# A change to a kernel

A Trainium2 kernel in raw Bass. Each change is traced through the code before it is run; then its result is given, and at the end why.

## The inputs

From the reference program:

~~~python
D_MODEL = 1024
BATCH = 1
SEQ = 256
DEPTH = 2
D_MIX = D_MODEL
HEAD_DIM = 64
A_HEADS = 6
A_DIM = A_HEADS * HEAD_DIM
IDX_HEADS = 4
IDX_DIM = 64
TOPK_MAX = 256
Q_BLOCK = 128
B_HEADS = 6
B_DK = 64
B_DV = 64
B_DIM = B_HEADS * B_DV
HGRN_CHUNK = 64
C_GROUPS = 4
C_DIM = D_MIX - A_DIM - B_DIM
C_GROUP_DIM = C_DIM // C_GROUPS
C_CHUNK = 128
ROPE_THETA = 10000.0
F_DENSE = 2816
N_EXPERTS = 8
TOP_K = 2
F_EXPERT = 3584
N_DENSE = (DEPTH + 1) // 2
N_MOE = DEPTH // 2
EPS = 1e-6
IN_WIDTHS = (A_DIM, HEAD_DIM, HEAD_DIM, IDX_HEADS * IDX_DIM, IDX_DIM, IDX_HEADS, B_HEADS * B_DK, B_HEADS * B_DK, B_HEADS * B_DV, B_HEADS * B_DV, 2 * C_DIM)
IN_DIM = sum(IN_WIDTHS)
NSA_HEADS = 6
NSA_KV_GROUPS = 2
NSA_REP = NSA_HEADS // NSA_KV_GROUPS
N_BRANCH = 3
CMP_LEN = 32
CMP_STRIDE = 16
CMP_HIDDEN = 2 * HEAD_DIM
SEL_BLOCK = 64
SEL_TOP_N = 16
WINDOW = 512
NSA_Q_BLOCK = 32
MLA_HEADS = 5
MLA_Q_RANK = 256
MLA_KV_RANK = 128
MLA_NOPE_DIM = 64
MLA_ROPE_DIM = 32
MLA_V_DIM = 64
def setup_inputs(seed=0):
    out = dict(first_inputs(seed))
    for name, value in second_inputs(seed + 1).items():
        if name != "x":
            out[name + "_2"] = value
    return out
def setup_inputs(seed=0):
    import zlib
    import numpy as np
    out = dict(_drawn_inputs(seed))
    spreads = {}
    factors = {'hgrn_out_norm': 5.238,
     'gmlp_vnorm_g': 7.005,
     'gmlp_vnorm_b': 5.12,
     'gmlp_b_s': 7.888,
     'ln1_gain_2': 2.981,
     'cmp_pos_k_2': 8.0,
     'cmp_pos_v_2': 11.847,
     'mla_q_norm_2': 8.0,
     'mla_kv_norm_2': 8.0,
     'ret_gn_gain_2': 6.437,
     'ln2_gain_2': 4.414}
    for name, (base, spread) in spreads.items():
        noise = np.random.default_rng([zlib.crc32(name.encode()), seed]).standard_normal(out[name].shape)
        drawn = base * np.exp(spread * noise) if base else spread * noise
        out[name] = __import__('jax').numpy.asarray(drawn.astype(out[name].dtype))
    for name, factor in factors.items():
        out[name] = (out[name] * factor).astype(out[name].dtype)
    return out
~~~

## The kernel

This version passes the check below. Parts that the changes do not touch are left out, as marked.

~~~python
from contextlib import ExitStack
import numpy as np
import concourse.bass as bass
from concourse import mybir
F32 = mybir.dt.float32
I32 = mybir.dt.int32
ALU = mybir.AluOpType
ACT = mybir.ActivationFunctionType
AX = mybir.AxisListType.X
P = 128
S = 256
D = 1024
KD = D // P
DEPTH = 2
HD = 64
# ... lines 16 to 19 left out
F_DENSE, F_EXPERT, D_FF, NE = 2816, 3584, 4096, 8
SLOTS, SLOT = 7, 4096
# ... lines 22 to 54 left out
    def rates(theta, dim, heads, at, width=P):
# ... lines 56 to 107 left out
def dense_ada(g):
# ... lines 109 to 114 stand in the diff
    for layer in range(DEPTH):
        out = before
        for i in IN1_ORDER:
            if i == 5:
                out += [("ada", 0, 4), ("ada", 0, 5)] * (layer == 0) + [("gmlp", layer)]
            out.append(("in1", layer, i))
# ... lines 121 to 123 left out
        if layer == 0:
            groups = ffn_groups(F_DENSE)
            for g in range(len(groups)):
                out += [("gate", g), ("up", g)]
                out += [("ada", *DENSE_ADA[n]) for n in dense_ada(g)]
                if g:
# ... lines 130 to 141 stand in the diff
        n = len(ffn_groups(D_FF))
        for g in range(n):
            after.append(("mup", layer, g))
            if g:
                after.append(("mdown", layer, g - 1))
        after.append(("mdown", layer, n - 1))
    assert len(experts) % SLOTS == 0
    return before, experts, after
BEFORE, EXPERTS, AFTER = stream_items()
# ... lines 151 to 170 left out
def program(nc, given, out, known, stop=None, dumps=None):
    count = Counts(known)
    up, at, now = count.up, count.at, count.now
    with ExitStack() as ctx:
        def sb(name, shape, dt=F32):
            return ctx.enter_context(nc.sbuf_tensor(name, shape, dt))
        def sem(name):
            return ctx.enter_context(nc.semaphore(name))
        ring = sb("ring", [P, SLOTS, SLOT])
# ... lines 180 to 183 left out
        hT = sb("hT", [P, KD, S])
# ... lines 185 to 192 left out
        acc = ctx.enter_context(nc.psum_tensor("acc", [P, 4, 512], F32))
        wrk = ctx.enter_context(nc.psum_tensor("wrk", [P, 4, 512], F32))
# ... lines 195 to 213 left out
        landed = [sem(f"landed{i}") for i in range(SLOTS)]
        freed_by_pe = sem("freed_by_pe")
        freed_by_dve = sem("freed_by_dve")
        pe_done, act_done = sem("pe_done"), sem("act_done")
        dve_done, pool_done = sem("dve_done"), sem("pool_done")
        ffn_up = sem("ffn_up")
        ffn_silu = sem("ffn_silu")
        ffn_act = sem("ffn_act")
        ffn_read = sem("ffn_read")
        picked = sem("picked")
        pick_turned = sem("pick_turned")
        pick_ready = sem("pick_ready")
        gathered = sem("gathered")
        tokens_ready = sem("tokens_ready")
        rows_ready = sem("rows_ready")
        scattered = sem("scattered")
# ... lines 230 to 252 stand in the diff
        for n, item in enumerate(BEFORE):
            note(n, item)
# ... lines 255 to 263 stand in the diff
        for i, item in enumerate(AFTER):
            note(FIRST_AFTER + i, item)
        def free_of(n):
            return free[n][0], free[n][1]
        def freeing(item):
            assert free[PLACE[item]][0] is freed_by_pe
            return free[PLACE[item]][1]
        def slot_of(item):
            return ring[:, PLACE[item] % SLOTS, :]
        def w_cols(item, width):
            return slot_of(item)[:, 0:KD * width].rearrange("p (k f) -> p k f", k=KD)
        def by_rows(w):
            return w.rearrange("(k p) f -> p k f", p=P)
# ... lines 277 to 336 left out
        for n, item in enumerate(BEFORE):
# ... lines 338 to 342 left out
        for i, item in enumerate(AFTER):
# ... lines 344 to 361 left out
        for half in range(2):
# ... lines 363 to 373 left out
        def body_sync(sp):
            sp.dma_start(const[:, FIRST], g["consts"][:, FIRST]).then_inc(c_landed, 16)
            sp.dma_start(c_rows[:, :], flat_rows(g["c"])).then_inc(c_landed, 16)
            sp.dma_start(xin, g["x"][0].rearrange("(t p) d -> p t d", p=P)).then_inc(x_landed, 16)
            for n, item in enumerate(BEFORE):
                if stop is not None and n >= stop[0]:
                    break
                if n >= SLOTS:
                    sp.wait_ge(*free_of(n - SLOTS))
                for place, src in loads(item):
# ... lines 384 to 399 stand in the diff
                sp.wait_ge(ordered, ORDERED)
                with sp.Fori(1, NE) as e:
                    which = sp.value_load(m_order[0:1, bass.ds(e, 1)], min_val=0, max_val=NE - 1)
                    for i, item in enumerate(EXPERTS):
                        n = FIRST_EXPERT + i
                        if i >= SLOTS:
                            s, v, d = free[n - SLOTS]
                            sp.wait_ge(s, e * d + v)
                        else:
                            s, v, d = free[n - SLOTS + len(EXPERTS)]
                            sp.wait_ge(s, e * d + (v - d))
# ... lines 411 to 418 left out
        ident, ones, headsum = K("ident"), K("ones"), K("headsum")
# ... lines 420 to 592 left out
        def norm_act(act, tag, x_ready, scale_of, shift_of, place=None, wait_scale=(), between=lambda: None):
# ... lines 594 to 615 left out
        def keep_busy_pe(pe, n, bank=acc):
# ... lines 617 to 783 left out
        Z = lambda o, *shape: carve(SCR, o, *shape)
# ... lines 785 to 899 left out
            dve.tensor_copy(b["place"], acc[b["p0"]:b["p0"] + HD, head % 2, 0:S]).then_inc(dve_done, up("dve", "head out", tag, head))
# ... lines 901 to 1274 left out
        def head_norm_dve(dve, l):
# ... lines 1276 to 1284 left out
            for lo, hi in ((0, 2), (2, 3)):
                n = (hi - lo) * S
                dve.tensor_tensor(mixT[:, 3 + lo:3 + hi, :], r_o[:, lo:hi, :], wrk[:, 1 + lo // 2, 0:n].rearrange("p (a t) -> p a t", t=S), ALU.mult)\
                   .then_inc(dve_done, up("dve", "b out", l) if lo else up("dve"))
        F_ACT = Z(0, 8, S)
# ... lines 1290 to 1295 stand in the diff
        def dense_items(g):
            return ("gate", g), ("up", g), ("down", g)
        def ffn_up_pe(pe, g, width, items, base, gbase, beside=lambda j: None):
            f, n = ffn_groups(width)[g]
            gate, up_ = items
            for j in range(n // P):
                i = base + 4 * g + j
                if i >= 3:
                    pe.wait_ge(ffn_act, i - 2)
# ... lines 1305 to 1600 left out
        LIGHT = HD
        HEAVY = NE // 2 - 1
        OVER = (P + 0.4) / HEAVY
        MIDDLE = LIGHT + HD // 2
        THIRTY = HD // 2
        all_routes = Z(9088, 4, NE + 1)
        in_routes = Z(9124, 6, NE + 1)
        in_gate, in_pos = in_routes[:, 0:2, :], in_routes[:, 2:4, :]
# ... lines 1609 to 1617 stand in the diff
        flat_acc = acc[:, :, :].rearrange("p b n -> p (b n)")
        def route_pe(pe):
            pe.wait_ge(*landing(("router",)))
            wr = slot_of(("router",))[:, 0:64].rearrange("p (k e) -> p k e", k=KD)
            for k in range(KD):
                pe.wait_ge(act_done, at("act", "h", ("ffn", 1), k))
                if k:
                    for t in range(2):
                        mm = pe.transpose(flat_acc[:, t * D + (k - 1) * P:t * D + k * P], hT[:, k - 1, t * P:(t + 1) * P], ident)
                    if k == 4:
                        mm.then_inc(pe_done, up("pe", "h half turned"))
# ... lines 1629 to 1662 left out
                dve.tensor_tensor(m_cmp[2 + t], m_cmp[2 + t], K("before").rearrange("p (a b) -> p a b", a=NE), ALU.mult)\
# ... lines 1664 to 1715 left out
            dve.tensor_tensor(o_same, o_same, K("before").rearrange("p (a b) -> p a b", a=NE), ALU.mult).then_inc(ordered, 1)
# ... lines 1717 to 1737 left out
        def by_count(eng, e, body):
            many = eng.value_load(m_many[0:1, bass.ds(e, 1)], min_val=0, max_val=1)
            with eng.If(many == 0):
                body(e, 1)
# ... lines 1742 to 1785 stand in the diff
                for k in range(KD):
                    for t in range(2):
                        mm = pe.matmul(wrkv[:, k, 0:width], m_h[:, t, k * P:(k + 1) * P], m_pick[:, t, 0:width],
# ... lines 1789 to 1796 stand in the diff
                pe.wait_ge(pick_ready, e + 1)
                pe.wait_ge(rows_ready, e + 1)
                for k in range(KD):
                    for b in range(blocks):
                        mm = pe.matmul(accv[:, k, :], m_rows[:, b, k * P:(k + 1) * P], m_wpickT[:, b, :],
                                       start=(b == 0), stop=(b == blocks - 1))
# ... lines 1803 to 1808 left out
            for k in JOINT_ORDER:
                mm = pe.matmul(accv[:, k, :], m_rows[:, 0, k * P:(k + 1) * P], m_wpickT[:, 0, :], start=True, stop=True)
# ... lines 1811 to 1829 stand in the diff
            with act.Fori(0, NE) as e:
                by_count(act, e, expert)
            act.wait_ge(share_added, NE + 1)
            act.activation(m_rows[:, 0, 0:1], m_rows[:, 0, 0:1], ACT.Copy).then_inc(last_rows, 1)
        def experts_any_dve(dve):
# ... lines 1835 to 1838 left out
                    dve.tensor_scalar(m_wpick[:, t, :], K("slot_ids"), pos_, gate_, ALU.is_equal, ALU.mult).then_inc(picked, 1)
# ... lines 1840 to 1850 stand in the diff
# ... lines 1851 to 1857 left out
            with dve.Fori(0, NE) as e:
# ... lines 1859 to 1865 stand in the diff
            return MOE + e * UP_TILES + i
        def light(e):
            return e % 2 == 1
        def middle(e):
            return not light(e) and e != 2
        def thin(e):
            return light(e) or middle(e)
        def room(e):
            return LIGHT if light(e) else MIDDLE if middle(e) else P
        def rows_at(e, half):
# ... lines 1876 to 1891 stand in the diff
# ... lines 1892 to 1894 left out
        def experts_few_pe(pe):
            def arrive(e, item):
# ... lines 1897 to 1980 stand in the diff
            def scatter_half(e, half):
                if thin(e):
                    for i in range(2):
                        for d in range(2):
                            rows, at_ = rows_at(e, d), (2 * half + i) * P
# ... lines 1986 to 1989 left out
                        for d in range(2) if middle(e) else ():
                            rows, at_ = quarter(2 * d + half), 512 + i * P
# ... lines 1992 to 2002 left out
            for e in range(NE):
# ... lines 2004 to 2006 left out
                if e:
                    pe.wait_ge(rows_ready, e)
# ... lines 2009 to 2011 left out
                up_(e, 1)
# ... lines 2013 to 2015 left out
                down_(e, 0)
# ... lines 2017 to 2025 stand in the diff
                for t in range(2):
                    mm = pe.transpose(acc[:, 2, t * P:(t + 1) * P], m_wpick[:, t, 0:P], ident)
                if middle(e):
                    pe.wait_ge(quarters_picked, 2 if e == 0 else e)
# ... lines 2030 to 2035 stand in the diff
                    turn_light(e, 3)
# ... lines 2037 to 2048 stand in the diff
# ... lines 2049 to 2053 left out
        def experts_few_act(act):
# ... lines 2055 to 2087 stand in the diff
            for e in range(NE):
                if thin(e):
                    slices(e)
                else:
# ... lines 2092 to 2098 stand in the diff
        def experts_few_dve(dve):
# ... lines 2100 to 2126 left out
            def after_slice(e, g):
                if g == 0 and e:
                    share(e, 0)
                if g == 1:
                    if e:
                        share(e, 1)
                    pick_weights(e)
                    dve.wait_ge(gathered, e + 1)
# ... lines 2135 to 2156 stand in the diff
                if thin(e):
# ... lines 2158 to 2341 left out
        STEPS = STEPS_FIRST + tuple(step for steps in BESIDE for step in steps)
# ... lines 2343 to 2543 left out
        def mlp_pe(pe, l):
            n = len(ffn_groups(D_FF))
            base = tile_base("mlp", l)
            for g_ in range(n + 1):
                if g_ < n:
# ... lines 2549 to 2551 left out
                    for j in range(4):
# ... lines 2553 to 2560 left out
                        mm.then_inc(ffn_up, 1)
                if g_ >= 1:
                    ffn_down_pe(pe, g_ - 1, D_FF, ("mdown", l, g_ - 1), base, 0, ("mlp", l))
        def mlp_dve(dve, l):
            base = tile_base("mlp", l)
            groups = ffn_groups(D_FF)
            for g_ in range(len(groups)):
                if g_ >= 2:
# ... lines 2569 to 2575 stand in the diff
            for m in range(KD):
                dve.wait_ge(*down_wait(("mlp", l), ("mdown", l, len(groups) - 1), m))
# ... lines 2578 to 2762 left out
    _, count = written(None, arrays, _bacc)
    nc, _ = written(count.names, arrays, _bacc)
    r = _run(nc, [{f"in_{name}_dram": a for name, a in arrays.items()}], core_ids=[0])
    return r.results[0]["out_0_dram"]
~~~

## The check

Each version is built for the chip and then run in the instruction-level simulator with its race detector on. The run must end, and the outputs must be finite and agree with the reference within bounds. A version can fail by a data race, a semaphore race, a deadlock, NaN or inf, wrong values, a read of memory that it has not written, or a refusal by the build. The simulator fills memory that was never written with NaN and refuses most reads of bytes that still belong to an earlier tile.

## Change 1, to the kernel above

~~~diff
--- before.py
+++ after.py
@@ -109,6 +109,9 @@
     return range(3 * g, min(3 * g + 3, len(DENSE_ADA)))
 def ffn_groups(width):
     return [(f, min(512, width - f)) for f in range(0, width, 512)]
+EXPERT_GROUPS = [(f, min(1024, F_EXPERT - f)) for f in range(0, F_EXPERT, 1024)]
+def expert_items(kind, g):
+    return [(kind, g, b) for b in range(EXPERT_GROUPS[g][1] // 512)]
 def stream_items():
     before = [("ada", 0, i) for i in range(4)]
     experts, after = [], []
@@ -130,12 +133,12 @@
                     out.append(("down", g - 1))
             out.append(("down", len(groups) - 1))
     before.append(("router",))
-    n = len(ffn_groups(F_EXPERT))
+    n = len(EXPERT_GROUPS)
     for g in range(n):
-        experts += [("egate", g), ("eup", g)]
+        experts += expert_items("egate", g) + expert_items("eup", g)
         if g:
-            experts.append(("edown", g - 1))
-    experts.append(("edown", n - 1))
+            experts += expert_items("edown", g - 1)
+    experts += expert_items("edown", n - 1)
     for layer in range(DEPTH):
         after += [("in2", layer, i) for i in range(3)] + [("cmp", layer)]
         after += [("in2", layer, i) for i in range(3, len(IN2))] + [("mla", layer), ("decay", layer)] + [("out2", layer, h) for h in range(2)]
@@ -230,23 +233,23 @@
         share_added = sem("share_added")
         ordered = sem("ordered")
         light_turned, light_ready = sem("light_turned"), sem("light_ready")
-        heavy_gate = sem("heavy_gate")
+        general_up = sem("general_up")
         first_picked = sem("first_picked")
         quarters_picked = sem("quarters_picked")
         last_rows, last_weights, last_share = sem("last_rows"), sem("last_weights"), sem("last_share")
         out_landed = sem("out_landed")
         free, counts = {}, {"pe": 0, "dve": 0, "up": 0}
-        UP_TILES = sum(n // P for _, n in ffn_groups(F_EXPERT))
-        FREED = sum(1 for i in EXPERTS if i[0] != "eup")
+        UP_TILES = F_EXPERT // P
+        FREED = len(EXPERTS)
         def note(n, item):
             kind = item[0]
             if kind == "decay" or (kind == "ada" and item[1:] >= (0, ADA_BY_PE)):
                 counts["dve"] += 1
                 free[n] = (freed_by_dve, counts["dve"], 0)
-            elif kind in ("up", "eup", "mup"):
-                width = {"up": F_DENSE, "eup": F_EXPERT, "mup": D_FF}[kind]
+            elif kind in ("up", "mup"):
+                width = {"up": F_DENSE, "mup": D_FF}[kind]
                 counts["up"] += ffn_groups(width)[item[-1]][1] // P
-                free[n] = (ffn_up, counts["up"], UP_TILES)
+                free[n] = (ffn_up, counts["up"], 0)
             else:
                 counts["pe"] += 1
                 free[n] = (freed_by_pe, counts["pe"], FREED)
@@ -255,9 +258,8 @@
         before_experts = dict(counts)
         for i, item in enumerate(EXPERTS):
             note(FIRST_EXPERT + i, item)
-        assert counts["pe"] - before_experts["pe"] == FREED and counts["up"] - before_experts["up"] == UP_TILES
+        assert counts["pe"] - before_experts["pe"] == FREED
         counts["pe"] += FREED * (NE - 1)
-        counts["up"] += UP_TILES * (NE - 1)
         for i in range(SLOTS):
             s_, v_, d_ = free[FIRST_EXPERT + len(EXPERTS) - SLOTS + i]
             free[FIRST_AFTER - SLOTS + i] = (s_, v_ + d_ * (NE - 1), 0)
@@ -384,16 +386,18 @@
                     sp.dma_start(place, src).then_inc(landed[n % SLOTS], 16)
             if stop is None:
                 sources = {"egate": g["moe_w_gate"], "eup": g["moe_w_up"], "edown": g["moe_w_down"]}
-                groups = ffn_groups(F_EXPERT)
                 def expert_load(item, n, which):
-                    f, w = groups[item[1]]
-                    src = sources[item[0]][0][which]
-                    if item[0] == "edown":
-                        sp.dma_start(ring[:, n % SLOTS, 0:w * KD].rearrange("p (j d) -> p j d", d=D),
-                                     src[f:f + w].rearrange("(j p) d -> p j d", p=P)).then_inc(landed[n % SLOTS], 16)
+                    kind, g_, b = item
+                    f, w = EXPERT_GROUPS[g_]
+                    src = sources[kind][0][which]
+                    if kind == "edown":
+                        f += 512 * b
+                        sp.dma_start(ring[:, n % SLOTS, :].rearrange("p (j d) -> p j d", d=D),
+                                     src[f:f + 512].rearrange("(j p) d -> p j d", p=P)).then_inc(landed[n % SLOTS], 16)
                     else:
-                        sp.dma_start(ring[:, n % SLOTS, 0:w * KD].rearrange("p (k f) -> p k f", k=KD),
-                                     by_rows(src)[:, :, f:f + w]).then_inc(landed[n % SLOTS], 16)
+                        ks = SLOT // w
+                        sp.dma_start(ring[:, n % SLOTS, :].rearrange("p (k f) -> p k f", k=ks),
+                                     by_rows(src)[:, ks * b:ks * b + ks, f:f + w]).then_inc(landed[n % SLOTS], 16)
                 for i, item in enumerate(EXPERTS):
                     sp.wait_ge(*free_of(FIRST_EXPERT + i - SLOTS))
                     expert_load(item, FIRST_EXPERT + i, 0)
@@ -1290,6 +1294,8 @@
         F_SIL = Z(2048, 4, S)
         def tile_base(kind, l):
             return {"dense": 0, "moe": F_DENSE // P, "mlp": F_DENSE // P + NE * UP_TILES + l * (D_FF // P)}[kind]
+        def up_base(l):
+            return F_DENSE // P + l * (D_FF // P)
         def group_base(kind, l):
             n_d, n_e, n_m = (len(ffn_groups(w)) for w in (F_DENSE, F_EXPERT, D_FF))
             return {"dense": 0, "moe": n_d, "mlp": n_d + NE * n_e + l * n_m}[kind]
@@ -1609,9 +1615,27 @@
         m_count, m_true, o_rank, o_over = Z(9178, NE), Z(9186, NE), Z(9194, NE), Z(9202, NE - 1)
         o_more, o_same, o_here = (Z(9210 + 64 * i, NE, NE) for i in range(3))
         o_part = Z(9402, 6, NE * NE).rearrange("p i (q e) -> p i q e", q=NE)
-        o_wide = Z(11322, NE)
-        M_SIL, M_ACT, M_TURNED = Z(0, 2, S + P), Z(768, 2, S + P), Z(1536, 2, S + P)
-        L_SIL, L_ACT, L_TURNED = Z(9786, 2, S), Z(10298, 2, S), Z(10810, 2, S)
+        o_wide = Z(11834, NE)
+        M_SIL, M_ACT, M_TURNED = Z(0, 768), Z(768, 768), Z(1536, 2, 768)
+        L_SIL, L_ACT, L_TURNED = Z(9786, 512), Z(10298, 512), Z(10810, 2, 512)
+        H_ACT, H_SIL = Z(0, 2, D), Z(2048, D)
+        E_ACT = [Z(0, 8, S), Z(9786, 8, S)]
+        GATE_AT, UP_AT = 0, 1024
+        flat_wrk = wrk[:, :, :].rearrange("p b n -> p (b n)")
+        def first_tile(g):
+            return 8 * g
+        def tiles_of(g):
+            return EXPERT_GROUPS[g][1] // P
+        def expert_cols(item):
+            w = EXPERT_GROUPS[item[1]][1]
+            return slot_of(item).rearrange("p (k f) -> p k f", k=SLOT // w)
+        def expert_rows(item):
+            return slot_of(item).rearrange("p (j d) -> p j d", d=D)
+        def item_ks(item):
+            n = SLOT // EXPERT_GROUPS[item[1]][1]
+            return [(n * item[2] + i, i) for i in range(n)]
+        def last_item(kind, g):
+            return expert_items(kind, g)[-1]
         y_sum = mixT
         MOE = tile_base("moe", 0)
         flat_mix = mixT[:, :, :].rearrange("p k t -> p (k t)")
@@ -1742,44 +1766,50 @@
             with eng.Else():
                 body(e, 2)
         def experts_any_pe(pe):
-            groups = ffn_groups(F_EXPERT)
+            n_groups = len(EXPERT_GROUPS)
             base = MOE
             def arrive(e, item):
                 n = PLACE[item]
                 mine = (n - FIRST_EXPERT) // SLOTS + 1
                 pe.wait_ge(landed[n % SLOTS], e * (16 * (len(EXPERTS) // SLOTS)) + (at_experts[n % SLOTS] + 16 * mine))
             def rise(e, g, width):
-                for j in range(4):
-                    i = base + 4 * g + j
-                    pe.wait_ge(ffn_act, e * UP_TILES + (i - 3))
-                    for item, lo in ((("egate", g), 0), (("eup", g), S)):
-                        if j == 0:
-                            arrive(e, item)
-                        w = w_cols(item, 512)
-                        for k in range(KD):
-                            mm = pe.matmul(wrk[:, j, lo:lo + width], w[:, k, j * P:(j + 1) * P], hT[:, k, 0:width],
-                                           start=(k == 0), stop=(k == KD - 1))
-                        if lo == 0 and j == 3:
-                            mm.then_inc(freed_by_pe, 1)
-                    mm.then_inc(ffn_up, 1)
+                for kind in ("egate", "eup"):
+                    for item in expert_items(kind, g):
+                        arrive(e, item)
+                for j in range(tiles_of(g)):
+                    i = first_tile(g) + j
+                    pe.wait_ge(ffn_act, e * UP_TILES + (base + i - 3))
+                    for kind, lo in (("egate", 0), ("eup", S)):
+                        for item in expert_items(kind, g):
+                            w = expert_cols(item)
+                            for k, at_ in item_ks(item):
+                                mm = pe.matmul(wrk[:, j % 4, lo:lo + width], w[:, at_, j * P:(j + 1) * P], hT[:, k, 0:width],
+                                               start=(k == 0), stop=(k == KD - 1))
+                        if kind == "eup":
+                            mm.then_inc(general_up, 1)
+                        elif j == tiles_of(g) - 1:
+                            mm.then_inc(freed_by_pe, len(expert_items(kind, g)))
+                pe.wait_ge(ffn_act, e * UP_TILES + (base + first_tile(g) + tiles_of(g)))
+                pe.transpose(wrk[:, 0, 0:P], ident, ident).then_inc(freed_by_pe, len(expert_items("eup", g)))
             def fall(e, g, blocks):
-                arrive(e, ("edown", g))
-                w = slot_of(("edown", g)).rearrange("p (j d) -> p j d", d=D)
-                pe.wait_ge(ffn_act, e * UP_TILES + (base + 4 * g + 4))
+                pe.wait_ge(ffn_act, e * UP_TILES + (base + first_tile(g) + tiles_of(g)))
                 if g == 0:
                     pe.wait_ge(share_added, e + 1)
-                if g == len(groups) - 1:
+                if g == n_groups - 1:
                     for b in range(blocks):
                         for t in range(2):
                             mm = pe.transpose(wrk[:, 3, b * S + t * P:b * S + (t + 1) * P], m_wpick[:, t, b * P:(b + 1) * P], ident)
                     mm.then_inc(pick_turned, 1)
-                for b in range(blocks):
-                    for n in range(2):
-                        for j in range(4):
-                            mm = pe.matmul(acc[:, 2 * b + n, :], F_ACT[:, 4 * (g % 2) + j, b * P:(b + 1) * P],
-                                           w[:, j, n * 512:(n + 1) * 512], start=(g == 0 and j == 0),
-                                           stop=(g == len(groups) - 1 and j == 3), skip_group_check=True)
-                mm.then_inc(freed_by_pe, 1)
+                for item in expert_items("edown", g):
+                    arrive(e, item)
+                    w = expert_rows(item)
+                    for b in range(blocks):
+                        for n in range(2):
+                            for j in range(4):
+                                mm = pe.matmul(acc[:, 2 * b + n, :], E_ACT[g % 2][:, 4 * item[2] + j, b * P:(b + 1) * P],
+                                               w[:, j, n * 512:(n + 1) * 512], start=(g == 0 and item[2] == 0 and j == 0),
+                                               stop=(g == n_groups - 1 and j == 3), skip_group_check=True)
+                    mm.then_inc(freed_by_pe, 1)
             def expert(e, blocks):
                 width = blocks * P
                 pe.wait_ge(picked, e * 4 + 4)
@@ -1789,8 +1819,8 @@
                                        start=(t == 0), stop=(t == 1))
                 mm.then_inc(gathered, 1)
                 pe.wait_ge(tokens_ready, e + 1)
-                for g in range(len(groups) + 1):
-                    if g < len(groups):
+                for g in range(n_groups + 1):
+                    if g < n_groups:
                         rise(e, g, width)
                     if g >= 1:
                         fall(e, g - 1, blocks)
@@ -1811,19 +1841,19 @@
                 if k % 2:
                     mm.then_inc(last_share, 1)
         def experts_any_act(act):
-            n = len(ffn_groups(F_EXPERT))
+            n = len(EXPERT_GROUPS)
             def expert(e, blocks):
                 width = blocks * P
                 act.wait_ge(gathered, e + 2)
                 act.activation(hT[:, :, 0:width], wrkv[:, :, 0:width], ACT.Copy).then_inc(tokens_ready, 1)
                 for i in range(UP_TILES):
-                    act.wait_ge(ffn_up, e * UP_TILES + (MOE + i + 1))
+                    act.wait_ge(general_up, e * UP_TILES + (i + 1))
                     act.wait_ge(ffn_act, e * UP_TILES + (MOE + i - 3))
                     act.activation(F_SIL[:, i % 4, 0:width], wrk[:, i % 4, 0:width], ACT.Silu).then_inc(ffn_silu, 1)
                 act.wait_ge(pick_turned, e + 1)
                 act.activation(m_wpickT[:, 0:blocks, :].rearrange("p b t -> p (b t)"), wrk[:, 3, 0:blocks * S], ACT.Copy)\
                    .then_inc(pick_ready, 1)
-                act.wait_ge(freed_by_pe, e * FREED + freeing(("edown", n - 1)))
+                act.wait_ge(freed_by_pe, e * FREED + freeing(last_item("edown", n - 1)))
                 act.activation(m_rows[:, 0:blocks, :].rearrange("p b d -> p (b d)"), flat_acc[:, 0:blocks * D], ACT.Copy)\
                    .then_inc(rows_ready, 1)
             act.wait_ge(ordered, ORDERED)
@@ -1840,11 +1870,11 @@
             def expert(e, blocks):
                 width = blocks * P
                 for i in range(UP_TILES):
-                    g, j = i // 4, i % 4
+                    g, j = i // 8, i % 8
                     if j == 0 and g >= 2:
-                        dve.wait_ge(freed_by_pe, e * FREED + freeing(("edown", g - 2)))
+                        dve.wait_ge(freed_by_pe, e * FREED + freeing(last_item("edown", g - 2)))
                     dve.wait_ge(ffn_silu, e * UP_TILES + (MOE + i + 1))
-                    dve.tensor_tensor(F_ACT[:, 4 * (g % 2) + j, 0:width], F_SIL[:, j, 0:width], wrk[:, j, S:S + width], ALU.mult)\
+                    dve.tensor_tensor(E_ACT[g % 2][:, j, 0:width], F_SIL[:, i % 4, 0:width], wrk[:, i % 4, S:S + width], ALU.mult)\
                        .then_inc(ffn_act, 1)
                 dve.wait_ge(pick_turned, e + 1)
                 pick(e + 1)
@@ -1859,7 +1889,7 @@
                 by_count(dve, e, expert)
             dve.wait_ge(share_added, NE + 1)
             dve.memset(m_wpickT[:, 0, :], 0.0).then_inc(last_weights, 1)
-        E_LAST = len(ffn_groups(F_EXPERT)) - 1
+        E_LAST = len(EXPERT_GROUPS) - 1
         moved = acc[:, 2:4, :].rearrange("p b (k t) -> p (b k) t", t=P)
         moved_out = acc[:, 2:4, :].rearrange("p b (h t) -> p (b h) t", t=S)
         def tile_of(e, i):
@@ -1876,16 +1906,16 @@
             return slice(half * LIGHT, half * LIGHT + LIGHT)
         def quarter(c):
             return slice(c * THIRTY, c * THIRTY + THIRTY)
-        def heavy_slice(e, g):
-            return (e - 2) * (E_LAST + 1) + g
-        def light_slice(e, g):
-            return (e if e < 2 else e - 1) * (E_LAST + 1) + g
-        def thin_width(e):
-            return S + P if middle(e) else S
-        def thin_tile(e, g, light_place, middle_place):
-            return (middle_place if middle(e) else light_place)[:, g % 2, :]
-        def slice_before(e, g):
-            return tile_of(e, max(0, 4 * g - 4))
+        def thin_slice(e, g):
+            return (e if e <= 2 else e - 1) * (E_LAST + 1) + g
+        def half_width(g):
+            return EXPERT_GROUPS[g][1] // 2
+        def quarter_width(g):
+            return EXPERT_GROUPS[g][1] // 4
+        def thin_width(e, g):
+            return half_width(g) + (quarter_width(g) if middle(e) else 0)
+        def expert_freed(e, kind, g):
+            return freed_by_pe, e * FREED + freeing(last_item(kind, g))
         def gather_pe(pe, e):
             for k in range(KD):
                 for t in range(2):
@@ -1897,84 +1927,102 @@
                 at_ = PLACE[item]
                 mine = (at_ - FIRST_EXPERT) // SLOTS + 1
                 pe.wait_ge(landed[at_ % SLOTS], e * (16 * (len(EXPERTS) // SLOTS)) + (at_experts[at_ % SLOTS] + 16 * mine))
+            def banks_read(e, g, kind):
+                if kind == "egate":
+                    pe.wait_ge(ffn_silu, tile_of(e, first_tile(g)))
+                else:
+                    pe.wait_ge(ffn_act, tile_of(e, first_tile(g)))
+                    if thin_slice(e, g):
+                        pe.wait_ge(light_ready, thin_slice(e, g))
             def rise(e, g):
-                for item, lo in ((("egate", g), 0), (("eup", g), S)):
-                    arrive(e, item)
-                    w = w_cols(item, 512)
-                    for j in range(4):
-                        if lo == 0:
-                            pe.wait_ge(ffn_act, tile_of(e, 4 * g + j) - 3)
+                for kind, lo in (("egate", GATE_AT), ("eup", UP_AT)):
+                    banks_read(e, g, kind)
+                    for item in expert_items(kind, g):
+                        arrive(e, item)
+                        w = expert_cols(item)
+                        for j in range(tiles_of(g)):
+                            for k, at_ in item_ks(item):
+                                mm = pe.matmul(flat_wrk[:, lo + j * P:lo + (j + 1) * P], w[:, at_, j * P:(j + 1) * P], hT[:, k, 0:P],
+                                               start=(k == 0 and j % 4 == 0), stop=(k == KD - 1), skip_group_check=True)
+                        mm.then_inc(freed_by_pe, 1)
+            def rise_light(e, g):
+                n2, n4 = half_width(g), quarter_width(g)
+                for kind, lo in (("egate", GATE_AT), ("eup", UP_AT)):
+                    banks_read(e, g, kind)
+                    for item in expert_items(kind, g):
+                        arrive(e, item)
+                        w = expert_cols(item)
+                        def halves():
+                            for k, at_ in item_ks(item):
+                                for h in range(2):
+                                    mm = pe.matmul(flat_wrk[h * HD:h * HD + HD, lo:lo + n2], hT[:, k, 0:HD], w[:, at_, h * n2:(h + 1) * n2],
+                                                   start=(k == 0), stop=(k == KD - 1), skip_group_check=True)
+                            return mm
+                        def quarters():
+                            for k, at_ in item_ks(item):
+                                for c in range(4):
+                                    mm = pe.matmul(flat_wrk[quarter(c), lo + n2:lo + n2 + n4], hT[:, k, LIGHT:MIDDLE],
+                                                   w[:, at_, c * n4:(c + 1) * n4], start=(k == 0 and n2 == 512), stop=(k == KD - 1),
+                                                   skip_group_check=True)
+                            return mm
+                        if not middle(e):
+                            mm = halves()
+                        elif item[2] == 0:
+                            halves()
+                            mm = quarters()
                         else:
-                            pe.wait_ge(ffn_silu, tile_of(e, 4 * g + j) + 1)
-                        for k in range(KD):
-                            mm = pe.matmul(wrk[:, j, lo:lo + P], w[:, k, j * P:(j + 1) * P], hT[:, k, 0:P],
-                                           start=(k == 0), stop=(k == KD - 1))
-                        if lo:
-                            mm.then_inc(ffn_up, 1)
-                        elif j == 3:
-                            mm.then_inc(freed_by_pe, 1)
-                        else:
-                            mm.then_inc(heavy_gate, 1)
-            def rise_light(e, g):
-                pe.wait_ge(ffn_act, slice_before(e, g))
-                for item, bank in ((("egate", g), 2 * (g % 2)), (("eup", g), 2 * (g % 2) + 1)):
-                    arrive(e, item)
-                    w = w_cols(item, 512)
-                    for k in range(KD):
-                        for half in range(2):
-                            mm = pe.matmul(wrk[half * HD:half * HD + HD, bank, 0:S], hT[:, k, 0:HD], w[:, k, half * S:half * S + S],
-                                           start=(k == 0), stop=(k == KD - 1), skip_group_check=True)
-                            if item[0] == "eup" and k >= KD - 2 and not middle(e):
-                                mm.then_inc(ffn_up, 1)
-                    if middle(e):
-                        for k in range(KD):
-                            for c in range(4):
-                                mm = pe.matmul(wrk[quarter(c), bank, S:S + P], hT[:, k, LIGHT:MIDDLE], w[:, k, c * P:(c + 1) * P],
-                                               start=False, stop=(k == KD - 1), skip_group_check=True)
-                                if item[0] == "eup" and k == KD - 1:
-                                    mm.then_inc(ffn_up, 1)
-                    if item[0] == "egate":
+                            quarters()
+                            mm = halves()
                         mm.then_inc(freed_by_pe, 1)
             def turn_light(e, g):
-                pe.wait_ge(ffn_act, tile_of(e, 4 * g + 4))
-                if middle(e):
-                    for c in range(3):
-                        mm = pe.transpose(wrk[:, 2 * (g % 2), c * P:(c + 1) * P], M_ACT[:, g % 2, c * P:(c + 1) * P], ident)
-                    mm.then_inc(light_turned, 1)
-                    return
-                if g:
-                    pe.wait_ge(light_ready, light_slice(e, g))
-                else:
-                    pe.wait_ge(rows_ready, e)
-                for c in range(2):
-                    mm = pe.transpose(acc[:, 1, c * P:(c + 1) * P], L_ACT[:, g % 2, c * P:(c + 1) * P], ident)
+                pe.wait_ge(ffn_act, tile_of(e, first_tile(g) + tiles_of(g)))
+                held = M_ACT if middle(e) else L_ACT
+                for c in range(thin_width(e, g) // P):
+                    mm = pe.transpose(flat_wrk[:, UP_AT + c * P:UP_AT + (c + 1) * P], held[:, c * P:(c + 1) * P], ident)
                 mm.then_inc(light_turned, 1)
             def fall(e, g):
-                arrive(e, ("edown", g))
-                w = slot_of(("edown", g)).rearrange("p (j d) -> p j d", d=D)
-                pe.wait_ge(ffn_act, tile_of(e, 4 * g + 4))
-                for h in range(2):
-                    for j in range(4):
-                        mm = pe.matmul(acc[:, h, :], F_ACT[:, 4 * (g % 2) + j, 0:P], w[:, j, h * 512:(h + 1) * 512],
-                                       start=(g == 0 and j == 0), stop=(g == E_LAST and j == 3), skip_group_check=True)
-                mm.then_inc(freed_by_pe, 1)
+                pe.wait_ge(ffn_act, tile_of(e, first_tile(g) + tiles_of(g)))
+                for item in expert_items("edown", g):
+                    arrive(e, item)
+                    w = expert_rows(item)
+                    for h in range(2):
+                        for j in range(4):
+                            at_ = (4 * item[2] + j) * P
+                            mm = pe.matmul(acc[:, h, :], H_ACT[:, g % 2, at_:at_ + P], w[:, j, h * 512:(h + 1) * 512],
+                                           start=(g == 0 and item[2] == 0 and j == 0), stop=(g == E_LAST and j == 3), skip_group_check=True)
+                    mm.then_inc(freed_by_pe, 1)
             def fall_light(e, g):
-                arrive(e, ("edown", g))
-                w = slot_of(("edown", g)).rearrange("p (j d) -> p j d", d=D)
-                pe.wait_ge(light_ready, light_slice(e, g) + 1)
-                turned = thin_tile(e, g, L_TURNED, M_TURNED)
-                for j in range(4):
-                    at_ = (j % 2) * P + (j // 2) * HD
-                    for h in range(2):
-                        mm = pe.matmul(acc[h * HD:h * HD + HD, 0, :], turned[:, at_:at_ + HD], w[:, j, h * 512:(h + 1) * 512],
-                                       start=(g == 0 and j == 0), stop=(g == E_LAST and j == 3), skip_group_check=True)
-                if middle(e):
-                    for j in range(4):
-                        at_ = S + j * THIRTY
-                        for c in range(4):
-                            mm = pe.matmul(acc[quarter(c), 1, 0:S], turned[:, at_:at_ + THIRTY], w[:, j, c * S:(c + 1) * S],
-                                           start=(g == 0 and j == 0), stop=(g == E_LAST and j == 3), skip_group_check=True)
-                mm.then_inc(freed_by_pe, 1)
+                pe.wait_ge(light_ready, thin_slice(e, g) + 1)
+                turned = (M_TURNED if middle(e) else L_TURNED)[:, g % 2, :]
+                per_half, per_quarter = half_width(g) // P, quarter_width(g) // P
+                for item in expert_items("edown", g):
+                    arrive(e, item)
+                    w = expert_rows(item)
+                    def halves():
+                        for j in range(4):
+                            n = 4 * item[2] + j
+                            at_ = (n % per_half) * P + (n // per_half) * HD
+                            for h in range(2):
+                                mm = pe.matmul(acc[h * HD:h * HD + HD, 0, :], turned[:, at_:at_ + HD], w[:, j, h * 512:(h + 1) * 512],
+                                               start=(g == 0 and n == 0), stop=(g == E_LAST and j == 3), skip_group_check=True)
+                        return mm
+                    def quarters():
+                        for j in range(4):
+                            n = 4 * item[2] + j
+                            at_ = half_width(g) + (n % per_quarter) * P + (n // per_quarter) * THIRTY
+                            for c in range(4):
+                                mm = pe.matmul(acc[quarter(c), 1, 0:S], turned[:, at_:at_ + THIRTY], w[:, j, c * S:(c + 1) * S],
+                                               start=(g == 0 and n == 0), stop=(g == E_LAST and j == 3), skip_group_check=True)
+                        return mm
+                    if not middle(e):
+                        mm = halves()
+                    elif item[2] == 0:
+                        halves()
+                        mm = quarters()
+                    else:
+                        quarters()
+                        mm = halves()
+                    mm.then_inc(freed_by_pe, 1)
             def gather(e):
                 pe.wait_ge(picked, 4 * e)
                 gather_pe(pe, e)
@@ -2017,9 +2065,6 @@
                 if thin(e):
                     turn_light(e, 1)
                 up_(e, 2)
-                down_(e, 1)
-                if thin(e):
-                    turn_light(e, 2)
                 if e:
                     pe.wait_ge(share_added, 2 * e)
                 pe.wait_ge(picked, 4 * e + 2)
@@ -2030,6 +2075,9 @@
                     for t in range(2):
                         mm = pe.transpose(acc[:, 2, S + t * P:S + (t + 1) * P], m_wpick[:, t, P:S], ident)
                 mm.then_inc(pick_turned, 1)
+                down_(e, 1)
+                if thin(e):
+                    turn_light(e, 2)
                 up_(e, 3)
                 down_(e, 2)
                 if thin(e):
@@ -2037,12 +2085,7 @@
                 if e + 1 < NE:
                     pe.wait_ge(pick_ready, e + 1)
                     gather(e + 1)
-                for g in range(4, E_LAST + 1):
-                    up_(e, g)
-                    down_(e, g - 1)
-                    if thin(e):
-                        turn_light(e, g)
-                down_(e, E_LAST)
+                down_(e, 3)
             pe.wait_ge(last_rows, 1)
             pe.wait_ge(last_weights, 1)
             for i in range(4):
@@ -2055,33 +2098,30 @@
             def tokens(e):
                 act.wait_ge(gathered, e + 1)
                 if e:
-                    act.wait_ge(ffn_up, tile_of(e, 0))
+                    act.wait_ge(*expert_freed(e - 1, "eup", E_LAST))
                 act.activation(hT[:, :, 0:room(e)], moved[:, :, 0:room(e)], ACT.Copy).then_inc(tokens_ready, 1)
             def weights(e):
                 act.wait_ge(pick_turned, e + 1)
                 blocks = 2 if middle(e) else 1
                 act.activation(m_wpickT[:, 0:blocks, :].rearrange("p b t -> p (b t)"), acc[:, 2, 0:blocks * S], ACT.Copy)\
                    .then_inc(*((pick_ready, 1) if e + 1 < NE else (last_weights, 1)))
+            def gates(e, g, place, width):
+                act.wait_ge(*expert_freed(e, "egate", g))
+                act.wait_ge(ffn_act, tile_of(e, first_tile(g)))
+                act.activation(place[:, 0:width], flat_wrk[:, GATE_AT:GATE_AT + width], ACT.Silu).then_inc(ffn_silu, tiles_of(g))
             def tiles(e):
-                for i in range(UP_TILES):
-                    if i == 12:
+                for g in range(E_LAST + 1):
+                    gates(e, g, H_SIL, EXPERT_GROUPS[g][1])
+                    if g == 2:
                         weights(e)
-                    g, j = i // 4, i % 4
-                    if j == 3:
-                        act.wait_ge(freed_by_pe, e * FREED + freeing(("egate", g)))
-                    else:
-                        act.wait_ge(heavy_gate, 3 * heavy_slice(e, g) + j + 1)
-                    act.wait_ge(ffn_act, tile_of(e, i - 3))
-                    act.activation(F_SIL[:, i % 4, 0:P], wrk[:, i % 4, 0:P], ACT.Silu).then_inc(ffn_silu, 1)
             def slices(e):
                 for g in range(E_LAST + 1):
-                    act.wait_ge(freed_by_pe, e * FREED + freeing(("egate", g)))
-                    act.wait_ge(ffn_act, slice_before(e, g))
-                    act.activation(thin_tile(e, g, L_SIL, M_SIL), wrk[:, 2 * (g % 2), 0:thin_width(e)], ACT.Silu).then_inc(ffn_silu, 4)
-                    act.wait_ge(light_turned, light_slice(e, g) + 1)
+                    gates(e, g, M_SIL if middle(e) else L_SIL, thin_width(e, g))
+                    act.wait_ge(light_turned, thin_slice(e, g) + 1)
                     if g >= 2:
-                        act.wait_ge(freed_by_pe, e * FREED + freeing(("edown", g - 2)))
-                    act.activation(thin_tile(e, g, L_TURNED, M_TURNED), wrk[:, 2 * (g % 2), 0:S + P] if middle(e) else acc[:, 1, 0:S], ACT.Copy).then_inc(light_ready, 1)
+                        act.wait_ge(*expert_freed(e, "edown", g - 2))
+                    turned, n = (M_TURNED if middle(e) else L_TURNED), thin_width(e, g)
+                    act.activation(turned[:, g % 2, 0:n], flat_wrk[:, UP_AT:UP_AT + n], ACT.Copy).then_inc(light_ready, 1)
                     if g == 2:
                         weights(e)
             tokens(0)
@@ -2092,7 +2132,7 @@
                     tiles(e)
                 if e + 1 < NE:
                     tokens(e + 1)
-                act.wait_ge(freed_by_pe, e * FREED + freeing(("edown", E_LAST)))
+                act.wait_ge(*expert_freed(e, "edown", E_LAST))
                 wide = 512 if light(e) else 512 + S if middle(e) else D
                 act.activation(m_rows[:, 0, 0:wide], flat_acc[:, 0:wide], ACT.Copy)\
                    .then_inc(*((rows_ready, 1) if e + 1 < NE else (last_rows, 1)))
@@ -2135,22 +2175,23 @@
                     if e + 1 < NE:
                         pick_tokens(e + 1, in_pos)
             def tiles(e):
-                for i in range(UP_TILES):
-                    g, j = i // 4, i % 4
-                    if j == 0 and g >= 2:
-                        dve.wait_ge(freed_by_pe, e * FREED + freeing(("edown", g - 2)))
-                    dve.wait_ge(ffn_silu, tile_of(e, i + 1))
-                    dve.wait_ge(ffn_up, tile_of(e, i + 1))
-                    dve.tensor_tensor(F_ACT[:, 4 * (g % 2) + j, 0:P], F_SIL[:, j, 0:P], wrk[:, j, S:S + P], ALU.mult).then_inc(ffn_act, 1)
-                    if j == 3:
-                        after_slice(e, g)
+                for g in range(E_LAST + 1):
+                    if g >= 2:
+                        dve.wait_ge(*expert_freed(e, "edown", g - 2))
+                    dve.wait_ge(ffn_silu, tile_of(e, first_tile(g) + tiles_of(g)))
+                    dve.wait_ge(*expert_freed(e, "eup", g))
+                    n = EXPERT_GROUPS[g][1]
+                    dve.tensor_tensor(H_ACT[:, g % 2, 0:n], H_SIL[:, 0:n], flat_wrk[:, UP_AT:UP_AT + n], ALU.mult).then_inc(ffn_act, tiles_of(g))
+                    after_slice(e, g)
             def slices(e):
                 for g in range(E_LAST + 1):
-                    dve.wait_ge(ffn_up, tile_of(e, 4 * g + 4))
-                    dve.wait_ge(ffn_silu, tile_of(e, 4 * g + 4))
-                    if light_slice(e, g) >= 2:
-                        dve.wait_ge(light_turned, light_slice(e, g) - 1)
-                    dve.tensor_tensor(thin_tile(e, g, L_ACT, M_ACT), thin_tile(e, g, L_SIL, M_SIL), wrk[:, 2 * (g % 2) + 1, 0:thin_width(e)], ALU.mult).then_inc(ffn_act, 4)
+                    dve.wait_ge(ffn_silu, tile_of(e, first_tile(g) + tiles_of(g)))
+                    dve.wait_ge(*expert_freed(e, "eup", g))
+                    if thin_slice(e, g):
+                        dve.wait_ge(light_turned, thin_slice(e, g))
+                    held, silu = (M_ACT, M_SIL) if middle(e) else (L_ACT, L_SIL)
+                    n = thin_width(e, g)
+                    dve.tensor_tensor(held[:, 0:n], silu[:, 0:n], flat_wrk[:, UP_AT:UP_AT + n], ALU.mult).then_inc(ffn_act, tiles_of(g))
                     after_slice(e, g)
             order_dve(dve)
             for e in range(NE):
@@ -2569,7 +2610,7 @@
                     dve.wait_ge(freed_by_pe, freeing(("mdown", l, g_ - 2)))
                 for j in range(4):
                     i = base + 4 * g_ + j
-                    dve.wait_ge(ffn_up, i + 1)
+                    dve.wait_ge(ffn_up, up_base(l) + 4 * g_ + j + 1)
                     dve.scalar_tensor_tensor(F_SIL[:, j, :], wrk[:, j, 0:S], 0.0, late_rstd, ALU.max, ALU.mult).then_inc(dve_done, up("dve"))
                     settle(dve, "dve", dve_done)
                     dve.tensor_tensor(F_ACT[:, 4 * (g_ % 2) + j, :], F_SIL[:, j, :], F_SIL[:, j, :], ALU.mult).then_inc(ffn_act, 1)
~~~

### Trace

1. The hunks in order.
   - `EXPERT_GROUPS` and `expert_items` are added: groups of 1024 columns and items keyed (kind, g, b). The `experts` stream is rebuilt from them.
   - `general_up` replaces `heavy_gate`. `UP_TILES`, `FREED` and `note` change, so "eup" is now freed through `freed_by_pe`.
   - The two "up" count lines go.
   - `expert_load` gets new source slices into `ring`.
   - `up_base` is added.
   - Scratch changes: `o_wide` moves to 11834, M_*, L_*, H_*, `E_ACT` and `flat_wrk` are laid out, and tile helpers are added.
   - `rise`, `fall`, act and dve of `experts_any` change: wrk banks 0-3, acc, `general_up`, `ffn_act`.
   - `E_LAST` is redefined, and `thin_slice` replaces `heavy_slice` and `light_slice`.
   - In `experts_few_pe`, `banks_read`, `rise`, `rise_light`, `turn_light`, `fall` and `fall_light` change, on wrk banks 0-1 (gate) and 2-3 (up) and acc.
   - The expert loop moves the pick transposes before `down_(e, 1)` and drops g >= 4.
   - ACT gets `gates`, `tiles` and `slices`; DVE gets `tiles` and `slices`; `mlp_dve` waits with `up_base`.

2. Stream. F_EXPERT = 3584 gives groups (0,1024), (1024,1024), (2048,1024), (3072,512). Items per kind are 2+2+2+1 = 7, so there are 21 in all. `assert len(experts) % SLOTS == 0` holds with 21 % 7 = 0. `FREED = len(EXPERTS)` is 21. The order is gate0 up0 gate1 up1 down0 gate2 up2 down1 gate3 up3 down2 down3. The PE loop runs up 0, 1, down 0, up 2, down 1, up 3, down 2, down 3, with one `freed_by_pe` per item, which is the same order.

3. Load shapes. At w = 1024, ks = 4096 // 1024 = 4, so item b carries k = 4b..4b+3; `item_ks` gives (4b+i, i). At w = 512, ks = 8. A down item takes 512 rows at f + 512*b and fills [P, 4, 1024]. The shapes agree on both sides.

4. Does `ffn_up` still count correctly after the experts? The dense part adds 22. No expert increments `ffn_up` now. The "mup" items continue from 22, and `up_base(l)` = 22 + 32*l. The DVE wait at l = 0, g_ = 0, j = 0 is 23, met by the first `mm.then_inc(ffn_up, 1)` of the mlp. The count closes.

5. General path, first trips. In `rise`, tile i uses bank j % 4 and waits for ffn_act >= base + i - 3, so tile i-4 has been read. ACT waits for `general_up` i + 1, one per tile, 28 per expert. The trailing transpose into `wrk[:, 0, 0:P]` follows a wait for every tile of the slice, so nobody reads bank 0. It releases the two "eup" items; the Trainium skill (TensorE) states that matmuls complete in program order, so the release stands behind the last weight read. At g = 3 it releases one. `fall` then puts the weight transposes in bank 3 with all tiles consumed. No fault here.

6. Few path, e = 0, which is middle. For g = 0, n2 = 512 and n4 = 256. Halves go to bank 0 at 0:512 and quarters to bank 1 at 512:768, each quadrant opened by its own start. For g = 3, n2 = 256 and n4 = 128 share bank 0. Halves run first with start, and quarters have `start=(k == 0 and n2 == 512)` = False. Since start clears bits over the whole bank of the written quadrants (Trainium skill, PSUM), the quarter columns find clear bits and overwrite. This is right.

7. Waits of e = 0. For g = 0, `thin_slice` is 0, so there is no `light_ready` wait. ACT reads gate columns 0:768 after the egate items are freed, while PE writes banks 2-3. DVE multiplies after silu and eup; `turn_light` waits for ffn_act >= `tile_of(0, 8)`, transposes into bank 2-3, and ACT copies and gives `light_ready` 1. For g = 1, eup waits for `light_ready` >= 1. The call `turn_light(e, 0)` lies in left-out lines; it has to precede `up_(e, 1)`, and those lines cannot be checked. Slices 2 and 3 repeat with 2 and 3, and ACT ends at 4.

8. e = 1 is light. `thin_slice` gives 4..7. Widths are 512 and 256, with L buffers at 9786 to 11834, clear of `o_wide` at 11834. `light_ready` ends at 8. The SCR reuse of L beside M is disjoint.

9. e = 2. `light(2)` is False, and `middle(e)` is `not light(e) and e != 2`, hence False, so `thin(2)` is False. This expert takes the heavy forms: `rise` and `fall` on PE, `tiles` on ACT and DVE. In `rise`, matmul start is `k == 0 and j % 4 == 0`, one clear per bank with the other tiles overwriting on clear bits, which is right for values.

10. What does `banks_read` ask of expert 2? `rise` calls it for "eup":
    `if thin_slice(e, g): pe.wait_ge(light_ready, thin_slice(e, g))`.
    With `(e if e <= 2 else e - 1) * (E_LAST + 1) + g`, e = 2 gives 8, 9, 10, 11 for g = 0..3. For g = 0 the value 8 is exactly what experts 0 and 1 delivered.

11. For g = 1 the wait is for 9. Who can deliver it? `light_ready` is incremented in the printed code only by ACT's `slices(e)`, once per slice. The ACT loop is `if thin(e): slices(e) else: tiles(e)`, and `tiles(2)` gives only `ffn_silu` and the pick weights. The ninth increment is that of e = 3, g = 0, which equals `thin_slice(3, 0)` + 1 = 9. So the heavy expert's slices are counted as thin ones.

12. Can ACT reach e = 3 without PE? ACT in `tiles(2)` finishes g = 0 and can finish the silu of g = 1, whose egate items PE has released. At g = 2 `gates` waits for `expert_freed(2, "egate", 2)`, which PE posts only after eup 1. DVE at g = 1 waits for `expert_freed(2, "eup", 1)`, which PE never posts. PE stands at light_ready >= 9. All three wait for one another, and SP then waits on the ring. The sequence is fixed at compile time and does not depend on timing.

13. Is the general path a way out? A route choice exists (`experts_any_*` and `experts_few_*`), but the deciding lines are left out. The few path is fitted to an ordinary balanced routing of 256 tokens with top 2 (rooms 96, 64, 128, 64, 96, 64, 96, 64 for 512 assignments), so the check's run most likely takes it.

14. Remaining places. ACT `weights(e)` at g = 2 reads acc bank 2 after `pick_turned`. PE now transposes the picks right after `up_(e, 2)`, waiting for `picked` 4e+2, which DVE's `after_slice(e, 1)` gives without needing slice 2. No cycle is made there. DVE `held` reuse waits for `light_turned` >= `thin_slice(e, g)`, called only for thin experts. `H_ACT` 0..2048 and `H_SIL` 2048..3072 overlay the M buffers, whose last use by expert 0 precedes expert 1's last items.

15. Weighing. Experts 0 and 1 show no race in the printed lines. The first certain fault on the few path is PE's wait for `light_ready` 9 in expert 2, slice 1, with 8 the most that can arrive. The forecast is a deadlock, subject only to the run taking the few path.

Verdict before the run: it deadlocks (chance of passing: 4 in 100).

### Result

The version deadlocked.

~~~text
DeadlockException: Deadlock detected!
simulate(): machine quiescent with 5 timeline(s) still parked — deadlock:
  Core 0: ACT waits for PE, PE waits for ACT.
  The program has branches, so an instruction said to be still to come may never run.
  Core 0: ACT is stuck at I-1234 (EventSemaphore, just before kernel.py:2111): freed_by_pe (Sem108) is 91 and must be >= 97. PE I-5976 (Matmult, kernel.py:1945) would add 1, but comes 32 instructions after I-5944, where PE is stuck; 187 more instructions would add to it.
  Core 0: PE is stuck at I-5944 (EventSemaphore, just before kernel.py:1945): light_ready (Sem128) is 8 and must be >= 9. ACT I-1250 (Activation, kernel.py:2124) would add 1, but comes 10 instructions after I-1234, where ACT is stuck; 19 more instructions would add to it.
  Core 0: SP is stuck at I-326 (DMACopy, kernel.py:399): freed_by_pe (Sem108) is 91 and must be >= 92. PE I-5976 (Matmult, kernel.py:1945) would add 1, but comes 32 instructions after I-5944, where PE is stuck; 187 more instructions would add to it.
  Core 0: PL is stuck at I-16121 (EventSemaphore, just after kernel.py:1263): barrier_Pool_Activation_PE_DVE_SP_gather (Sem96) is 0 and must be >= 4. ACT I-16112 (Drain, just after kernel.py:2711) would add 1, but comes 732 instructions after I-1234, where ACT is stuck; 3 more instructions would add to it.
  ... the rest is left out
~~~

## Trying a fix

Step 11 found it: PE at I-5944 lacks `light_ready` 9, holding 8; ACT's 91 against 97 is step 12's cycle. DVE's line is cut. Heavy expert 2 may still require 8, but must add no slices; mending `thin_slice` itself corrects the count at its source.

~~~diff
--- before.py
+++ after.py
@@ -1908,5 +1908,5 @@
             return slice(c * THIRTY, c * THIRTY + THIRTY)
         def thin_slice(e, g):
-            return (e if e <= 2 else e - 1) * (E_LAST + 1) + g
+            return (e if e <= 2 else e - 1) * (E_LAST + 1) + (g if thin(e) else 0)
         def half_width(g):
             return EXPERT_GROUPS[g][1] // 2
~~~

Expert 2 now waits for 8 at every slice, which experts 0 and 1 deliver, so the copies out of banks 2 and 3 stay guarded. Thin experts keep their counts, with expert 3 continuing at 8. The heavy path beyond slice 0, the later ring turns and the `mlp_dve` counts now run for the first time; the printed lines show no cycle there, but left-out lines could hide a race. Chance of passing: 83 in 100.

The patched version passed the check.

The run confirms the corrected count: expert 2's later slices and the rest of what this run executes pass the check (not run on a chip). The general path is not shown by this run. The patch cures the fault and gives up no overlap; the repeated waits for 8 are already met. The forecast's "beyond slice 0 ... for the first time" is too wide, since PE had already released slice 1's gate items. The printed lines show no other call to mend.

## Why change 1 failed

A wait never passes when an increment that it still needs comes only behind it on the waiting chain. The rule is in the code: `banks_read` serves both kinds of expert, while `slices(e)`, the one place that adds to `light_ready`, serves thin ones. The passing kernel before the change had no `light_ready` wait in the heavy `rise`.

A chip on this path would hang as well (not run).

The trace in hindsight. Steps 10 to 12 decided it, and the message and the run of the patched version bear them out. One sentence of step 12 is false: "All three wait for one another". The cycle is PE and ACT alone, as the message says; DVE waits for PE's up items of slice 1, but neither of the two is parked on DVE. The forecast does not rest on it. Step 13 guessed that the run takes the few path; the result settles that it does. Step 7 left open where `turn_light(e, 0)` stands; experts 0 and 1 ran through, so its place let them pass. The general path of step 5 is not shown by these runs.

To carry over. When a wait value is computed by a formula that counts one kind of iteration, and the wait stands in a helper that another kind also calls, run the formula for the other kind at each of its trips, not only the first, and find who brings the semaphore to that value before the wait.
